# A change to a kernel

A Trainium2 kernel in Tile. Each change is traced through the code before it is run; then its result is given, and at the end why.

## The inputs

From the reference program:

~~~python
D_MODEL = 1024
BATCH = 1
SEQ = 512
DEPTH = 2
CHUNK = 64
GDN_HEADS = 8
GDN_DK = 128
GDN_DV = 128
GDN_CONV = 4
GDN_QK = GDN_HEADS * GDN_DK
GDN_V = GDN_HEADS * GDN_DV
GDN_IN = 2 * GDN_QK + 2 * GDN_V + 2 * GDN_HEADS
GDN_DT_MIN = 1e-3
GDN_DT_MAX = 1e-1
S5_GROUP = 16
S5_GROUPS = D_MODEL // S5_GROUP
S5_STATE = 64
S5_DT_MIN = 1e-3
S5_DT_MAX = 1e-1
D_FF = 11 * D_MODEL // 4
N_EXPERTS = 8
TOP_K = 2
D_FF_EXPERT = D_FF // 2
N_EVEN = (DEPTH + 1) // 2
N_ODD = DEPTH // 2
ALPHA = (2 * DEPTH) ** 0.25
BETA_INIT = (8 * DEPTH) ** -0.25
LN_EPS = 1e-5
NORM_EPS = 1e-6
HEAD_DIM = 64
A_HEADS = 6
A_NOPE = 64
A_ROPE = 32
A_V = 64
Q_LORA = 768
KV_LORA = 256
ROPE_THETA = 10000.0
B_HEADS = 6
DILATED_PATTERNS = ((128, 1), (512, 4), (2048, 16))
C_HEADS = 4
IDX_HEADS = 8
IDX_DIM = 64
TOPK_MAX = 256
Q_BLOCK = 128
A_WIDTH = A_HEADS * A_V
B_WIDTH = B_HEADS * HEAD_DIM
C_WIDTH = C_HEADS * HEAD_DIM
MIX_WIDTH = A_WIDTH + B_WIDTH + C_WIDTH
N_ALIBI = B_HEADS + C_HEADS
def setup_inputs(seed=0):
    out = dict(first_inputs(seed))
    for name, value in second_inputs(seed + 1).items():
        if name != "x":
            out[name + "_2"] = value
    return out
def setup_inputs(seed=0):
    import zlib
    import numpy as np
    out = dict(_drawn_inputs(seed))
    spreads = {}
    factors = {'gdn_norm_g': 6.693,
     's5_lam_re': 8.0,
     's5_lam_im': 3.652,
     's5_log_dt': 3.563,
     's5_b_re': 4.418,
     's5_b_im': 4.339,
     's5_c_re': 4.316,
     's5_c_im': 4.614,
     'moe_b_router': 8.0,
     'b_ada_2': 6.07,
     'q_norm_g_2': 8.0,
     'kv_norm_g_2': 8.0,
     'w_uk_2': 2.756}
    for name, (base, spread) in spreads.items():
        noise = np.random.default_rng([zlib.crc32(name.encode()), seed]).standard_normal(out[name].shape)
        drawn = base * np.exp(spread * noise) if base else spread * noise
        out[name] = jnp.asarray(drawn.astype(out[name].dtype))
    for name, factor in factors.items():
        out[name] = (out[name] * factor).astype(out[name].dtype)
    return out
~~~

## The kernel

This version passes the check below. Parts that the changes do not touch are left out, as marked.

~~~python
import math
from contextlib import ExitStack
import numpy as np
import concourse.bass as bass
import concourse.tile as tile
from concourse import mybir
from concourse._compat import with_exitstack
FT = mybir.dt.float32
FR = mybir.dt.float32r
I32 = mybir.dt.int32
U8 = mybir.dt.uint8
AF = mybir.ActivationFunctionType
OP = mybir.AluOpType
# ... lines 14 to 16 left out
D = 1024
T = 512
# ... lines 19 to 30 left out
class Core:
# ... lines 32 to 46 left out
    def bank(self, tag, name):
        ids = self.groups[tag]
        ids.append(ids.pop(0))
        return self.ps.tile([128, 512], FT, tag=f"b{ids[-1]}", name=name, bufs=1)
    def hi(self, dst, src, **kw):
        return self.nc.scalar.activation(dst, src, AF.Copy, **kw)
    def lo(self, dst, src, hi, eng=None):
        return (eng or self.nc.vector).tensor_tensor(dst, src, hi.bitcast(FT), op=OP.subtract)
    def weights(self, src, k, n, dst=None, pin=False):
# ... lines 56 to 63 left out
        hs, ls = [], []
        for k0 in range(0, k, kp):
# ... lines 66 to 75 left out
            hs.append(h.rearrange("p (k n) -> p k n", n=n))
            ls.append(l.rearrange("p (k n) -> p k n", n=n))
        return Parts(hs, kp), Parts(ls, kp)
    def mm3(self, ps, wh, wl, xh, xl, start, stop):
        mm = self.nc.tensor.matmul
        mm(ps, wh, xh, start=start, stop=False)
        mm(ps, wh, xl, start=False, stop=False)
        mm(ps, wl, xh, start=False, stop=stop)
    def mm3s(self, ps, ah, al, wh, wl, start, stop):
        mm = self.nc.tensor.matmul
        mm(ps, ah, wh, start=start, stop=False)
        mm(ps, ah, wl, start=False, stop=False)
        mm(ps, al, wh, start=False, stop=stop)
# ... lines 89 to 101 left out
    def row(self, ps, col):
        self.nc.tensor.transpose(ps, col.to_broadcast([128, 128]), self.ident)
# ... lines 104 to 115 left out
    def ln_begin(self, pool, tag=None, bufs=1, sq=None):
        if tag:
            t = pool.tile([128, 4, T], FT, tag=tag, name="ln4", bufs=bufs)
            self.acc1, self.acc2, self.sq = t[:, 0], t[:, 1], (t[:, 2], t[:, 3])
        else:
            self.acc1, self.acc2 = (pool.tile([128, T], FT, tag=f"acc{i}", name=f"acc{i}") for i in (1, 2))
            self.sq = sq or [pool.tile([128, T], FT, tag=f"sq{i}", name=f"sq{i}") for i in (0, 1)]
    def ln_add(self, m, last):
# ... lines 124 to 128 left out
        else:
            sq = self.sq() if callable(self.sq) else self.sq[m % 2]
            nc.scalar.activation(sq, r, AF.Square)
            eng = nc.vector if last else nc.gpsimd
            eng.tensor_tensor(self.acc1, self.acc1, r, op=OP.add)
            eng.tensor_tensor(self.acc2, self.acc2, sq, op=OP.add)
    def ln_end(self, g, b, tag="pc", parts=True, each=None, eps=LN_EPS, mod=None, tmp=None):
        nc, sm = self.nc, self.small
        st = self.bank(tag, "lnst")
        for j, a in enumerate((self.acc1, self.acc2)):
# ... lines 139 to 142 left out
        nc.vector.tensor_scalar(mean, st[:, :8], 1.0 / D, None, op0=OP.mult)
# ... lines 144 to 150 left out
        pa = self.bank(tag, "lna")
        pb = self.bank(tag, "lnb")
        for j, p in enumerate((pa, pb)):
# ... lines 154 to 161 left out
        for m in range(10):
            if m < 8:
                order(nc.vector.tensor_tensor(x[:, m], x[:, m], pa, op=OP.mult))
# ... lines 165 to 180 left out
    def gdn(self, dram):
        with ExitStack() as ctx:
            g1 = ctx.enter_context(self.tc.tile_pool(name="g1", bufs=1))
            g2 = ctx.enter_context(self.tc.tile_pool(name="g2", bufs=2))
            self._gdn(g1, g2, dram)
    def _gdn(self, g1, g2, dram):
        nc, tc, A = self.nc, self.tc, self.A
        mm = nc.tensor.matmul
# ... lines 189 to 194 stand in the diff
            nc.sync.dma_start(self.x32[:, k, :], A["xT"][:, k, :])
        alog = g1.tile([128, 2, 8], FT, name="alog")
        nc.gpsimd.dma_start(alog, A["gdn_ad"].rearrange("(o a) h -> o a h", o=1).to_broadcast([128, 2, 8]))
        cw = g1.tile([128, 24, 4], FT, name="cw")
        nc.gpsimd.dma_start(cw, A["conv_w"])
        ng = g1.tile([128, 128], FT, name="ng")
        nc.gpsimd.dma_start(ng, A["gdn_norm_g"].to_broadcast([128, 128]))
        lmask = g1.tile([128, 3, 128], FT, name="lmask")
        nc.gpsimd.dma_start(lmask, A["lmask"])
        eye = g1.tile([64, 16, 16], FT, name="eye")
        nc.gpsimd.dma_start(eye, A["eye16"].rearrange("(o r) c -> o r c", o=1).to_broadcast([64, 16, 16]))
# ... lines 206 to 212 stand in the diff
                mm(pv[:, i, :], self.x32[:, k, i * 128:(i + 1) * 128], wba[:, k, :],
                   start=(k == 0), stop=(k == 7))
        beta = g1.tile([128, 4, 8], FT, name="beta")
        nc.scalar.activation(beta, pv[:, :, 0:8], AF.Sigmoid)
        z = g1.tile([128, 4, 8], FT, name="zz")
        nc.vector.tensor_tensor(z, pv[:, :, 8:16], alog[:, None, 1, :].to_broadcast([128, 4, 8]), op=OP.add)
# ... lines 219 to 232 left out
        for c in (13, 11, 9, 7, 5, 3, 1):
            nc.vector.tensor_tensor(pl, pl, s2, op=OP.mult)
            nc.vector.tensor_scalar(pl, pl, 2.0 / c, None, op0=OP.add)
        nc.vector.tensor_tensor(pl, pl, s, op=OP.mult)
        nc.vector.scalar_tensor_tensor(pl, z, 0.0, pl, op0=OP.max, op1=OP.add)
# ... lines 238 to 244 stand in the diff
        nc.vector.tensor_copy(G.rearrange("p a i h -> p (a i h)"), pg[:, :64])
        ex = g1.tile([128, 3, 4, 8], FT, name="ex")
        nc.scalar.activation(ex[:, 0:2], G, AF.Exp)
        nc.vector.tensor_tensor(z, G[:, 1], G[:, 0], op=OP.subtract)
        nc.scalar.activation(ex[:, 2], z, AF.Exp)
# ... lines 250 to 253 left out
        def project_z(pair):
            w = self.weights(A["w_z"][pair], 8, 256)
            for i in range(4):
                p = self.bank("pp", "pz")[:, :256]
                for k in range(8):
                    a = slice(i * 128, (i + 1) * 128)
                    self.mm3s(p, self.xh[:, k, a], self.xl[:, k, a], w[0][:, k], w[1][:, k], start=(k == 0), stop=(k == 7))
                zt = zall[:, pair, i]
                nc.scalar.activation(zt.rearrange("p h d -> p (h d)"), p, AF.Silu)
                nc.gpsimd.tensor_tensor(zt, zt, ng[:, None, :].to_broadcast([128, 2, 128]), op=OP.mult)
        def project(h):
            w1 = self.weights(A["w_qk"][h], 8, 256)
            w2 = self.weights(A["w_v"][h], 8, 128)
            outs = []
            for j in range(3):
                p = self.bank("pp", "pp")
                wh, wl = (w1, w1, w2)[j]
# ... lines 271 to 277 stand in the diff
                    nc.vector.scalar_tensor_tensor(y[:, t:], p[:, :T - t], c4[:, 3 - t:4 - t], y[:, t:],
                                                   op0=OP.mult, op1=OP.add)
                nc.scalar.activation(y, y, AF.Silu)
                outs.append(y)
            return outs
        def c_(t, i):
            return t[:, i * 128:(i + 1) * 128]
        f4 = lambda t: t.rearrange("p i n -> p (i n)")
# ... lines 286 to 293 stand in the diff
            for i in range(4):
# ... lines 295 to 303 stand in the diff
            ss = sm.tile([128, 8], FT, tag="ss", name="ss")
            nc.vector.tensor_scalar(ss, pss[:, :8], NORM_EPS, None, op0=OP.add)
            rn = o["rn"] = sm.tile([128, 8], FT, tag="rn", name="rn")
            self.rsqrt(rn, ss, 8)
            rk = rn[:, 4:8]
            cols = sm.tile([128, 4, 4], FT, tag="cols", name="cols")
            nc.vector.scalar_tensor_tensor(cols[:, 2], rk, -1.0, beta[:, :, h], op0=OP.mult, op1=OP.mult)
# ... lines 311 to 349 stand in the diff
            yield
        img = [dram.tile([8, 129, 128], FT, name=f"gdn_img{i}") for i in range(3)]
        whole = lambda t, q: t[q, 0:128].rearrange("q s c -> s q c")
        zero = g2.tile([128, 4, 128], FT, tag="LT", name="zero", bufs=4)
        nc.gpsimd.memset(zero, 0.0)
# ... lines 355 to 359 left out
        def invert():
            v = nc.vector
            Lb = g1.tile([64, 16, 16], FT, tag="Lb", name="Lb")
            nc.sync.dma_start(Lb, blocks(img[0]))
            V = g1.tile([64, 16, 16], FT, tag="V", name="V")
            u = g1.tile([64, 16, 16], FT, tag="Vu", name="Vu")
            nc.gpsimd.tensor_copy(V, eye)
            for s in range(15):
                n, m = 15 - s, s + 1
                w = [64, n, m]
                t = u[:, :n, :m]
                v.tensor_tensor(t, Lb[:, s, m:16, None].to_broadcast(w), V[:, s:m, 0:m].to_broadcast(w), op=OP.mult)
                v.tensor_tensor(V[:, m:16, 0:m], V[:, m:16, 0:m], t, op=OP.add)
            Vt = g1.tile([64, 16, 16], FT, tag="Vu", name="Vt")
            nc.gpsimd.tensor_copy(Vt, V.rearrange("p r c -> p c r"))
            D = [g1.tile([128, 8, 128], FT, tag=f"D{i}", name=f"D{i}") for i in (0, 1)]
            for i, t in enumerate((V, Vt)):
                e = (nc.sync, nc.scalar)[i]
                e.dma_start(blocks(img[1 + i]), t)
                e.dma_start(D[i], whole(img[1 + i], slice(0, 8)))
            return D
        def back(h, o, D):
# ... lines 382 to 394 stand in the diff
                    for i in range(4):
                        mm(c_(p, i), Bt[:, i], Pm[:, i], start=True, stop=True)
                    b = Bn if l else big("Bn", 2)
                    nc.vector.tensor_tensor(f4(b), f4(Bn), p, op=OP.add)
                    Bn = b
                    p = self.bank("pc", "ptr")
                    for i in range(4):
                        nc.tensor.transpose(c_(p, i), Bn[:, i], ident)
                    if l == 0:
                        Bt = big("Bt", 2)
                    nc.scalar.activation(f4(Bt), p, AF.Copy)
                else:
                    for i in range(4):
                        mm(c_(p, i), Pm[:, i], Bt[:, i], start=True, stop=True)
                    nc.vector.tensor_tensor(f4(Bt), f4(Bt), p, op=OP.add)
                yield
            p = self.bank("pc", "pw")
            for i in range(4):
                mm(c_(p, i), kb[:, i], Bt[:, i], start=True, stop=True)
            wT = big("Pm", 2)
            nc.scalar.activation(f4(wT), p, AF.Copy, scale=-1.0)
            yield
            S = g2.tile([128, 128], FT, tag="S", name="S")
            junk = g2.tile([128, 128], FT, tag="junk", name="junk")
            ms = sm.tile([128, 4], FT, tag="ms", name="ms")
            oc = big("Bn", 2)
            for i in range(4):
                pn = self.bank("pc", "pn")
                mm(pn[:, :128], Bt[:, i], vb[:, i], start=True, stop=(i == 0))
                if i:
                    mm(pn[:, :128], wT[:, i], S, start=False, stop=True)
                vn = g2.tile([128, 128], FT, tag="vn", name="vn")
                nc.scalar.activation(vn, pn[:, :128], AF.Copy)
                po = self.bank("pc", "po")
                if i:
                    mm(po[:, :128], c_(qT, i), S, start=True, stop=False)
                mm(po[:, :128], QT[:, i], vn, start=(i == 0), stop=True)
                if i < 3:
                    mm(po[:, 128:256], kd[:, i], vn, start=True, stop=True)
# ... lines 434 to 438 left out
                nc.scalar.activation(junk, po[:, :128], AF.Square, accum_out=ms[:, i:i + 1])
                nc.scalar.activation(oc[:, i], po[:, :128], AF.Copy)
                yield
            f = sm.tile([128, 4], FT, tag="f", name="f")
            sq = sm.tile([128, 4], FT, tag="sq4", name="sq4")
            rq = sm.tile([128, 4], FT, tag="rq", name="rq")
            nc.vector.tensor_scalar(rq, rn[:, 0:4], 128.0 ** -0.5, None, op0=OP.mult)
            nc.vector.tensor_tensor(sq, rq, rq, op=OP.mult)
            nc.vector.tensor_tensor(sq, sq, ms, op=OP.mult)
            nc.vector.tensor_scalar(sq, sq, 1.0 / 128, NORM_EPS, op0=OP.mult, op1=OP.add)
            self.rsqrt(f, sq, 4)
            nc.vector.tensor_tensor(f, f, rq, op=OP.mult)
            zt = zall[:, h // 2, :, h % 2, :]
            for i in range(4):
# ... lines 453 to 478 stand in the diff
            for i in range(4):
                nc.tensor.transpose(c_(p, i), zall[:, h // 2, i, h % 2, :], ident)
            self.hi(self.xh[:, h, :], p)
            self.lo(self.xl[:, h, :], p, self.xh[:, h, :])
        self.x32 = self.xp.tile([128, 8, T], FT, tag="x32", name="x32")
        for k in range(8):
            nc.gpsimd.dma_start(self.x32[:, k, :], A["xT"][:, k, :])
        self.acc1, self.acc2 = (g2.tile([128, T], FT, tag=t, name="acc", bufs=4) for t in ("kb", "kd"))
        self.sq = lambda: g2.tile([128, T], FT, tag="vb", name="sq", bufs=4)
        for c in range(4):
            w = self.weights(A["w_o"][c], 8, 256)
            for j in range(2):
                m = 2 * c + j
                p = self.bank("pp", "pout")
# ... lines 493 to 500 left out
    def ffn(self):
        nc, tc, A = self.nc, self.tc, self.A
        with ExitStack() as ctx:
# ... lines 504 to 507 left out
            for hf in range(2):
                hh = f1.tile([128, 11, T], FR, tag="hh", name="hh")
                hl = f1.tile([128, 11, T], FR, tag="hl", name="hl")
                for f in range(11):
                    w = self.weights(A["w_13"][hf * 11 + f], 8, 256)
                    ps = []
                    for j in range(2):
                        p = self.bank("pc", "pf")
                        ms = slice(j * 128, (j + 1) * 128)
                        for k in range(8):
                            self.mm3(p, w[0][:, k, ms], w[1][:, k, ms], self.xh[:, k], self.xl[:, k], k == 0, k == 7)
                        ps.append(p)
# ... lines 520 to 524 left out
                    if hf or f > 1:
                        with tc.high_priority(-100), tc.issue_after(self.ln_last.ins):
                            next(ada, None)
                if hf:
                    self.ln_begin(f1, sq=lambda: f2.tile([128, T], FT, tag="s", name="sq"))
                for m in range(8):
                    w = self.weights(A["w_2"][hf, m], 11, 128)
                    p = self.bank("pp", "pf2")
# ... lines 533 to 538 left out
                    else:
                        with tc.high_priority(-100), tc.issue_after(self.ln_last.ins):
                            next(ada, None)
            self.ln_end(*lg)
    def cmul(self, eng, pool, o, a, b, shape, tag, conj=False):
        t = [pool.tile(list(shape), FT, tag=f"{tag}{i}", name=f"{tag}{i}") for i in range(2)]
# ... lines 545 to 555 left out
    def reduce_by(self, r, n, x, parts):
        for i, c in enumerate(parts):
# ... lines 558 to 575 left out
        v.tensor_tensor(y, y, e.bitcast(FT), op=OP.mult)
    def s5_prep(self, b1, b2):
        nc, tc, A = self.nc, self.tc, self.A
        v, g = nc.vector, nc.gpsimd
        mm = nc.tensor.matmul
# ... lines 581 to 611 left out
        for k in (1, 2, 4):
            sl, one = slice(1, k + 1), slice(k, k + 1)
            w = [128, k, 32]
            self.cmul(v, b2, [ap[:, i, k + 1:2 * k + 1] for i in range(2)], [ap[:, i, sl] for i in range(2)],
                      [ap[:, i, one].to_broadcast(w) for i in range(2)], w, "s5m")
        rv = b1.tile([128, 2, 32, 8], FT, name="s5rv")
        for s in range(8):
            nc.scalar.activation(rv[:, :, :, s], ap[:, :, 7 - s], AF.Copy)
# ... lines 620 to 629 left out
        for B in range(4):
# ... lines 631 to 634 left out
            nc.scalar.activation(tab[:, 2], er[:, q, None].to_broadcast([128, 8, 64]), AF.Copy)
            g.memset(tab[:, 2, :, 0:1], 0.0)
            for k in (1, 2, 4, 8, 16, 32):
                w = [128, 8, k]
                self.cmul(g, b2, [tab[:, i, :, k:2 * k] for i in range(2)], [tab[:, i, :, 0:k] for i in range(2)],
                          [tab[:, i, :, k - 1:k].to_broadcast(w) for i in range(2)], w, "s5m")
# ... lines 641 to 652 left out
        self.cmul(g, b2, [bb[:, 0], bb[:, 1]], [bc[:, 0], bc[:, 1]],
                  [f[i][:, :, None].to_broadcast(w) for i in range(2)], w, "s5m")
        for hb in range(8):
# ... lines 656 to 658 left out
            self.cmul(g, b2, [ca[:, 0], ca[:, 1]],
                      [bc[:, 2 + i, q, None, :].to_broadcast(w) for i in range(2)],
                      [ap[:, i, :, q].rearrange("p t q -> p q t")[:, :, :, None].to_broadcast(w) for i in range(2)],
                      w, "s5m")
            nc.scalar.activation(ca[:, 1], ca[:, 1], AF.Copy, scale=-1.0)
# ... lines 664 to 666 left out
            self.cmul(g, b2, [gg[:, 0], gg[:, 1]], [bb[:, i, q, None, :].to_broadcast(w) for i in range(2)],
                      [rv[:, i, q, :, None].to_broadcast(w) for i in range(2)], w, "s5m")
            gt = b2.tile([128, 4, 2, 128], FT, tag="s5gt", name="s5gt")
            for i in range(2):
                p = self.bank("pt", "pgt")
# ... lines 672 to 674 left out
                nc.scalar.activation(gt[:, :, i], p.rearrange("p (j n) -> p j n", n=128), AF.Copy)
# ... lines 676 to 678 left out
            for i in range(2):
                for m in range(2):
                    r_ = slice(64 * m, 64 * m + 64)
                    nc.scalar.activation(bd[r_, i, :, 16 * m:16 * m + 16], bb[r_, i, q], AF.Copy)
            p = self.bank("pt", "pk")
# ... lines 684 to 689 left out
            nc.scalar.activation(kp[:, 128:], p[:, :128], AF.Copy)
# ... lines 691 to 697 left out
    def s5(self):
        nc, tc, A = self.nc, self.tc, self.A
        v, g = nc.vector, nc.gpsimd
        mm = nc.tensor.matmul
        with ExitStack() as ctx:
            b1 = ctx.enter_context(tc.tile_pool(name="b1", bufs=1))
            b2 = ctx.enter_context(tc.tile_pool(name="b2", bufs=2))
# ... lines 705 to 725 left out
            def project(B):
                for mp in range(2):
                    w = self.weights(A["w_s5"][2 * B + mp], 8, 128)
                    p = self.bank("pp", "pu")
                    for k in range(8):
                        self.mm3(p, w[0][:, k], w[1][:, k], self.xh[:, k], self.xl[:, k], k == 0, k == 7)
                    nc.scalar.activation(u32[:, B, :, mp], p.rearrange("p (j s) -> p s j", s=8), AF.Copy)
            def front(B):
                Gt, Tab = load_in(B)
                un = b2.tile([128, 8, 8, 16], FT, tag="un", name="un", bufs=1)
                for hf in range(2):
                    p = self.bank("pc", "pun")
                    for s in range(4):
                        nc.tensor.transpose(p[:, s * 128:(s + 1) * 128],
                                            u32[:, B, 4 * hf + s].rearrange("p m j -> p (m j)"), ident)
                    nc.scalar.activation(un[:, :, 4 * hf:4 * hf + 4].rearrange("p q s c -> p s q c"),
                                         p.rearrange("p (s q c) -> p s q c", q=8, c=16), AF.Copy)
                U = b2.tile([128, 8, 2, 64], FT, tag="U", name="U")
                for hf in range(2):
                    p = self.bank("pc", "pU")
                    for q in range(4):
                        nc.tensor.transpose(p[:, q * 128:(q + 1) * 128], un[:, 4 * hf + q].rearrange("p s c -> p (s c)"), ident)
                    nc.vector.tensor_copy(U[:, 4 * hf:4 * hf + 4].rearrange("p q m j -> p (q m j)"), p)
                pS = [self.bank("pc", f"pS{i}") for i in range(2)]
                for q in range(8):
                    for i in range(2):
                        for m in range(2):
                            mm(pS[i][64 * m:64 * m + 64, 64 * q:64 * q + 64],
                               Gt[:, q // 4, q % 4, i, 64 * m:64 * m + 64], U[:, q, m],
                               start=True, stop=True, tile_position=(0, 64 * m))
                tb = [Tab[:, i].rearrange("p q j -> p (q j)") for i in range(3)]
                sh = [128, 512]
                V = [b2.tile(sh, FT, tag=f"V{i}", name=f"V{i}", bufs=1) for i in range(2)]
                self.cmul(v, b1, V, pS, tb[:2], sh, "s5v", conj=True)
                for i in range(2):
                    v.tensor_tensor_scan(V[i], tb[2], V[i], 0.0, op0=OP.mult, op1=OP.add)
                Hs = [b2.tile([128, 8, 65], FT, tag=f"Hs{i}", name=f"Hs{i}") for i in range(2)]
                for i in range(2):
                    g.memset(Hs[i][:, :, 0:1], 0.0)
                q3 = lambda t: t.rearrange("p (q j) -> p q j", j=64)
                self.cmul(v, b1, [Hs[i][:, :, 1:65] for i in range(2)], [q3(V[i]) for i in range(2)],
                          [q3(tb[i]) for i in range(2)], [128, 8, 64], "s5v")
                return U, Hs
            def back(B, U, Hs):
                Tt, Ca = load_out(B)
                Yn = b2.tile([128, 8, 8, 16], FT, tag="Yn", name="Yn", bufs=1)
                for hf in range(2):
                    p = self.bank("pc", "pY")
                    for qq in range(4):
                        q = 4 * hf + qq
                        for m in range(2):
                            o = p[64 * m:64 * m + 64, 128 * qq:128 * qq + 128]
                            ks = slice(64 * m, 64 * m + 64)
                            mm(o, U[:, q, m], Tt[:, hf, 2 * qq + m], start=True, stop=False,
                               tile_position=(0, 64 * m))
                            for i in range(2):
                                mm(o, Hs[i][ks, q, 0:64],
                                   Ca[ks, hf, i, qq, 1:9].rearrange("p t c -> p (t c)"),
                                   start=False, stop=(i == 1), tile_position=(64 * m, 64 * m))
                    nc.scalar.activation(Yn[:, :, 4 * hf:4 * hf + 4].rearrange("p t q c -> p q t c"),
                                         p.rearrange("p (q t c) -> p q t c", t=8, c=16), AF.Copy)
                ps = []
                for hf in range(2):
                    p = self.bank("pc", "pYt")
                    for t in range(4):
                        nc.tensor.transpose(p[:, t * 128:(t + 1) * 128], Yn[:, 4 * hf + t].rearrange("p q c -> p (q c)"), ident)
                    ps.append(p.rearrange("p (t m j) -> p t m j", m=2, j=64))
                ys = []
                for m in range(2):
                    mt = 2 * B + m
                    y = b2.tile([128, 64, 8], FT, tag="y", name="y")
                    for hf in range(2):
                        ts_ = slice(4 * hf, 4 * hf + 4)
                        v.scalar_tensor_tensor(y[:, :, ts_].rearrange("p j t -> p t j"), u32[:, B, ts_, m],
                                               dsk[:, mt:mt + 1], ps[hf][:, :, m], op0=OP.mult, op1=OP.add)
                    yf = y.rearrange("p j t -> p (j t)")
                    ys.append(yf)
                hid = u32[:, B].rearrange("p s m j -> p (s m j)")
                for m in range(2):
                    nc.scalar.activation(hid[:, m * T:(m + 1) * T], ys[m], AF.Gelu)
            prev = None
            for B in range(4):
                project(B)
                now = (B,) + front(B)
                for j in range(3 * B, 3 * B + 3):
                    self.ada_sum(b1, j)
                if prev:
                    back(*prev)
                prev = now
            back(*prev)
# ... lines 816 to 820 left out
    def moe(self):
        with ExitStack() as ctx:
            m1 = ctx.enter_context(self.tc.tile_pool(name="m1", bufs=1))
# ... lines 824 to 827 left out
    def _glu(self, m1, m2):
        nc, tc, A = self.nc, self.tc, self.A
        v = nc.vector
        mm = nc.tensor.matmul
        pin = tc.keep_in_program_order
        gr = m2.tile([128, D], FT, tag="y", name="gr")[:6]
# ... lines 834 to 836 left out
        gh = m2.tile([128, D], FR, tag="y", name="gh")[:6]
# ... lines 838 to 840 left out
        self.gb = m1.tile([128, D], FR, tag="gb", name="gb")[:6]
# ... lines 842 to 848 left out
        v.tensor_tensor(dgw[:, :, 128:136], wr, lg[:, :, None].to_broadcast([128, 8, 8]), op=OP.mult)
        red = self.mc.tile([128, 2, 8], FT, name="red")
        v.tensor_reduce(red[:, 0], dgw[:, :, 128:136].rearrange("p k e -> p e k"), op=OP.add, axis=AX.X)
        v.tensor_tensor(wr, wr, lb[:, :, None].to_broadcast([128, 8, 8]), op=OP.mult)
        v.tensor_reduce(red[:, 1], wr.rearrange("p k e -> p e k"), op=OP.add, axis=AX.X)
        p = self.bank("pt", "prb")
# ... lines 855 to 860 left out
        self.s2 = self.bank("pt", "s2")
        s2a = self.s2a = self.mc.tile([128, 4], FT, name="s2a")
        tmp = lambda n: m2.tile([128, T], FT, tag="xg", name=n)
        for m in range(8):
            w = self.weights(A["w_glu"][m], 8, 256)
            ps = []
            for j in range(2):
                p = self.bank("pp", "pglu")
                ms = slice(j * 128, (j + 1) * 128)
                for k in range(8):
                    self.mm3(p, w[0][:, k, ms], w[1][:, k, ms], self.xh[:, k], self.xl[:, k], k == 0, k == 7)
                ps.append(p)
# ... lines 873 to 877 left out
            sq = acc if m == 0 else tmp("sq")
            nc.scalar.activation(sq, r, AF.Square)
            if 0 < m < 7:
                v.tensor_tensor(acc, acc, sq, op=OP.add)
            if m >= 6:
                for i in range(4):
                    j = 4 * (m - 6) + i
                    mm(self.s2[:, j:j + 1], (acc if m == 6 else sq)[:, i * 128:(i + 1) * 128], self.ones[:, :1],
# ... lines 886 to 888 left out
            for hf in range(2):
                p = self.bank("pc", "prn")[:, :274].rearrange("p (i n) -> p i n", n=137)
# ... lines 891 to 893 left out
                nc.scalar.activation(rn[:, 2 * hf:2 * hf + 2, m], p, AF.Copy)
    def _moe(self, m1, m2):
        nc, tc, A = self.nc, self.tc, self.A
        v, g = nc.vector, nc.gpsimd
        mm = nc.tensor.matmul
# ... lines 899 to 903 left out
        bc = lambda t: t[:, :, None].to_broadcast([128, 4, 8])
# ... lines 905 to 914 left out
        pin(v.tensor_reduce(L, rn[:, :, :, 128:137].rearrange("p i m c -> p i c m"), op=OP.add, axis=AX.X))
        mu, va, rs = t4("mu"), t4("va_"), t4("rs")
        ms = mc.tile([128, 4, 2], FT, name="ms_")
        pin(v.tensor_scalar(mu, L[:, :, 8], 1.0 / D, None, op0=OP.mult))
        pin(v.tensor_tensor(va, self.s2[:, 4:8], self.s2a, op=OP.add))
        pin(v.tensor_scalar(ms[:, :, 0], mu, -1.0, None, op0=OP.mult))
        pin(v.tensor_tensor(rs, mu, mu, op=OP.mult))
        pin(v.scalar_tensor_tensor(va, va, 1.0 / D, rs, op0=OP.mult, op1=OP.subtract))
        pin(v.tensor_scalar(va, va, 0.0, LN_EPS, op0=OP.max, op1=OP.add))
        self.rsqrt(rs, va, 4, pin=True)
        pin(v.tensor_tensor(ms[:, :, 1], va, rs, op=OP.mult))
        cols = mc.tile([128, 4, 3, 2], FR, name="ncol")
        pin(v.tensor_copy(cols[:, :, 0], ms))
        pin(v.tensor_tensor(cols[:, :, 1], ms, cols[:, :, 0].bitcast(FT), op=OP.subtract))
        pin(v.tensor_copy(cols[:, :, 2], ms))
# ... lines 930 to 955 left out
        pp = self.bank("pp", "ppos")
# ... lines 957 to 973 left out
        XG = [m1.tile([128, 2, 8, 2, 128], FR, tag="xg0", name="xg")]
# ... lines 975 to 1007 left out
        XG.append(m1.tile([128, 2, 8, 2, 128], FR, tag="xg1", name="xg"))
        after = ExitStack()
# ... lines 1010 to 1103 left out
        def expert(e, blocks, xt, start=None, nxt=None, first=(), then=None, over=False):
# ... lines 1105 to 1158 left out
            for b in blocks:
# ... lines 1160 to 1170 left out
                nc.scalar.activation(y[:, :512], py[b][0], AF.Copy)
# ... lines 1172 to 1177 left out
        def own_y(b):
            return [XG[1][:, a].rearrange("p k b n -> p (k b n)")[:, b * D:(b + 1) * D] for a in range(2)]
        def spill(e):
# ... lines 1181 to 1193 left out
            for i in range(4):
                for j in range(2):
                    d = self.raw.tile([128, 2048], FT, tag="raw", name="yspill")[:, :D]
# ... lines 1197 to 1201 left out
        for e in range(NE):
            if e == NE - 1:
                lo = m1.tile([128, 4, D], FT, tag="xg0", name="ylo")
                hi = [m2.tile([128, D], FT, tag=t, name="yhi") for t in ("y", "y", "xg", "xg")]
# ... lines 1206 to 1231 left out
        y2 = self.xp.tile([128, 4, D], FT, tag="x32", name="y2")
# ... lines 1233 to 1235 left out
        banks = ["pc"] * 4 + ["pp"] * 3 + ["pt"]
# ... lines 1237 to 1250 left out
        pin(v.tensor_scalar(mu, mu, 1.0 / D, None, op0=OP.mult))
        pin(v.tensor_tensor(rs, mu, mu, op=OP.mult))
        pin(v.scalar_tensor_tensor(va, va, 1.0 / D, rs, op0=OP.mult, op1=OP.subtract))
# ... lines 1254 to 1277 left out
    def moe_begin(self, pool, dram):
# ... lines 1279 to 1284 left out
        nc.sync.dma_start(self.rc, A["router_c"].rearrange("(o a) e -> o a e", o=1).to_broadcast([128, 2, 8]))
# ... lines 1286 to 1290 left out
        nc.sync.dma_start(self.iota, A["iota"].to_broadcast([128, 256]))
# ... lines 1292 to 1295 left out
        nc.scalar.activation(self.z1, zero[:, 0:1].bitcast(FT), AF.Copy)
        zy = pool.tile([128, 256], FT, tag="zy", name="zy")
        g.memset(zy, 0.0)
        for e in range(NE):
            g.dma_start(self.y_d[256 * e + 128:256 * e + 256, :].rearrange("p (a n) -> p a n", n=256),
                        zy[:, None, :].to_broadcast([128, 4, 256]))
    def moe_scratch(self, dram):
        self.xn_d = dram.tile([T, D], FT, name="xn_d")
        self.x_d = [dram.tile([128, 8, T], FT, name=f"x_d{i}") for i in range(2)]
        self.y_d = dram.tile([NE * 256, D], FT, name="y_d")
        self.yo_d = dram.tile([256, D], FT, name="yo_d")
# ... lines 1307 to 1311 left out
    def ada(self, pool):
# ... lines 1313 to 1318 left out
        for l in range(2):
            for c in range(6):
                acc = pool.tile([128, T], FT, tag="acc1", name="adaacc")
                for u in range(2):
# ... lines 1323 to 1330 left out
                    if u == 0:
                        yield
                nc.scalar.dma_start(self.ada_d[6 * l + c], acc)
                yield
    def ada_sum(self, pool, j):
# ... lines 1336 to 1342 left out
        p = self.bank("pt", "pada")
# ... lines 1344 to 1349 left out
    def second(self, dram):
        with ExitStack() as ctx:
            s1 = ctx.enter_context(self.tc.tile_pool(name="s1", bufs=1))
# ... lines 1353 to 1372 left out
    def attend(self, s1, h, q, k, rows, vals, bias, scale, pv):
        nc, v = self.nc, self.nc.vector
        kw = {} if rows.stop - rows.start == 128 else dict(tile_position=(rows.start, 0))
        PT = s1.tile([128, 4, T], FT, tag="PT", name="PT", bufs=2)
        for i in range(4):
# ... lines 1378 to 1392 left out
            nc.scalar.activation(dst, src, AF.Copy)
        hs = 64 * (h % 2)
        for j in range(4):
            nc.tensor.matmul(pv[hs:hs + 64, 128 * j:], vals[:, j], PT[:, j, 128 * j:], start=(j == 0), stop=(j == 3),
                             tile_position=(0, hs))
    def _second(self, l, s1):
        nc, tc, A = self.nc, self.tc, self.A
        v, g = nc.vector, nc.gpsimd
        mm = nc.tensor.matmul
# ... lines 1402 to 1409 left out
        def project(w, j):
            p = self.bank("pp", "pp")
            ms = slice(128 * j, 128 * j + 128)
            for k in range(8):
                self.mm3(p, w[0][:, k, ms], w[1][:, k, ms], xh[:, k], xl[:, k], k == 0, k == 7)
            return p
        def natural(w, n, i, kn=4, ah=None, al=None):
            ah, al = (xh, xl) if ah is None else (ah, al)
            p = self.bank("pp", "pn")[:, :n]
# ... lines 1419 to 1425 left out
        for u in range(2):
            w = unit(u)
            for j in range(2):
                nc.scalar.activation(iq[:, 2 * u + j], project(w, j), AF.Copy, scale=0.125)
        p = project(self.weights(A["w2_ik"][l], 8, 128), 0)
        ik = s1.tile([128, T], FT, tag="q", name="ik", bufs=2)
        nc.scalar.activation(ik[0:64], p[0:64], AF.Copy)
# ... lines 1433 to 1438 left out
        for i in range(4):
            p = natural(w, 264, i)
            nc.scalar.activation(vc[:, i], p[:, :256], AF.Copy)
# ... lines 1442 to 1445 left out
        for par in range(2):
            rs = slice(64, 128) if par == 0 else slice(0, 64)
            for t in range(3):
                nc.scalar.activation(K6[rs, 2 * t + par], p[rs], AF.Copy)
# ... lines 1450 to 1472 left out
        for u in range(3):
            w = unit(2 + u)
            for j in range(2):
                t = 2 * u + j
                nc.scalar.activation(X1[:, t], project(w, j), AF.Copy, scale=0.125 if t < 3 else 1.0)
        w = [self.weights(A["w2_nb"][l, u], 4, 384) for u in range(2)]
        for i in range(4):
            nc.scalar.activation(bv[:, i], natural(w, 384, i), AF.Copy)
        cqk = s1.tile([128, 4, T], FT, tag="ic", name="cqk")
        for u in range(2):
            w = unit(5 + u)
            for j in range(2):
                nc.scalar.activation(cqk[:, 2 * u + j], project(w, j), AF.Copy, scale=1.0 if u else 0.125)
        ck = s1.tile([128, 4, T], FR, tag="PT", name="ck", bufs=2)
        w = unit(7)
        cr, sq = [], []
        for j in range(2):
            p = project(w, j)
            t = s1.tile([128, T], FT, tag="s", name="cr", bufs=4)
            nc.scalar.activation(t, p, AF.Copy, scale=self.qg[:, l, 6 + j:7 + j])
            cr.append(t)
            t = s1.tile([128, T], FT, tag="s", name="sq", bufs=4)
            nc.scalar.activation(t, p, AF.Square)
            sq.append(t)
        v.tensor_tensor(sq[0], sq[0], sq[1], op=OP.add)
        R = self.rms_row(sq[0], 256)
# ... lines 1499 to 1503 left out
        for t in range(3):
            p = self.bank("pp", "puk")
            for k in range(2):
                ms = slice(128 * t, 128 * t + 128)
                self.mm3(p, w[0][:, k, ms], w[1][:, k, ms], ck[:, k], ck[:, 2 + k], k == 0, k == 1)
            nc.scalar.activation(K6[0:64, 2 * t], p[0:64], AF.Copy)
# ... lines 1510 to 1512 left out
        for i in range(4):
            nc.scalar.activation(va[:, i], natural([w], 384, i, 2, ck[:, 0:2], ck[:, 2:4]), AF.Copy)
        gt = self.xp.tile([128, 8, T], FT, tag="x32", name="gt")
        def gates(u):
            w = unit(8 + u)
            for j in range(2):
                nc.scalar.activation(gt[:, 2 * u + j], project(w, j), AF.Silu)
# ... lines 1520 to 1552 left out
        for u in range(3):
            w = unit(12 + u)
            for j in range(2):
                t = 2 * u + j
                p = project(w, j)
# ... lines 1558 to 1562 left out
                else:
                    sq = s1.tile([128, T], FT, tag="s", name="sq", bufs=4)
                    nc.scalar.activation(sq, p, AF.Square)
                    v.tensor_tensor(ss, ss, sq, op=OP.add)
# ... lines 1567 to 1569 left out
        for h in range(6):
# ... lines 1571 to 1573 left out
            p = self.bank("pp", "puq")
            ms = slice(128 * (h % 2), 128 * (h % 2) + 128)
            for k in range(6):
                self.mm3(p, w[0][:, k, ms], w[1][:, k, ms], cq[:, 0, k], cq[:, 1, k], k == 0, k == 5)
# ... lines 1578 to 1592 left out
        for c in range(4):
            w = self.weights(A["w2_out"][l, c], 8, 256)
            for j in range(2):
                m = 2 * c + j
                p = project(w, j)
# ... lines 1598 to 1615 left out
        v.tensor_tensor(t[:, 1], b, m[:, 8:16], op=OP.mult)
        v.tensor_tensor(t[:, 1], t[:, 1], m[:, 0:8], op=OP.add)
        return t[:, 0], t[:, 1]
@with_exitstack
def fused_kernel(ctx, tc, A, out, dbg=None, stages=None):
# ... lines 1621 to 1627 stand in the diff
    with tc.tile_pool(name="pr1", bufs=1) as b1, tc.tile_pool(name="pr2", bufs=1) as b2:
        with tc.issue_after(K.ln_last.ins):
            K.s5_prep(b1, b2)
        K.ffn()
    K.dump("xb", K.x32)
    with tc.tile_pool(name="mc", bufs=1) as mc:
        K.moe_begin(mc, dram)
        K.s5()
        K.moe()
    K.dump("xd", K.x32)
    K.groups = dict(pp=[4, 5], sc=[0, 1, 2], tp=[3, 7], pv=[6])
    K.second(dram)
def _layout(v):
# ... lines 1641 to 1649 left out
    qk = np.concatenate([q.reshape(D, 8, 1, 128), k.reshape(D, 8, 1, 128)], axis=2).reshape(D, 2048)
# ... lines 1651 to 1661 left out
    w13 = np.concatenate([v["ffn_w1"][0].reshape(D, 22, 1, 128), v["ffn_w3"][0].reshape(D, 22, 1, 128)], axis=2)
    A["w_13"] = ktile(w13.reshape(D, 2 * FF), 256)
# ... lines 1664 to 1673 left out
    glu = v["s5_w_glu"][0].reshape(D, 2, 8, 128).transpose(0, 2, 1, 3).reshape(D, 2 * D)
# ... lines 1675 to 1677 left out
    for s in range(0, FE, 256):
        e = min(s + 256, FE)
        w = np.concatenate([w1[:, :, s:e], w3[:, :, s:e]], axis=2)
        blocks.append(w.reshape(NE, 2, 4, 128, -1).transpose(0, 1, 3, 2, 4).reshape(NE, -1))
    A["moe13"] = c(np.concatenate(blocks, axis=1))
    w2 = v["moe_w2"][0].reshape(NE, 11, 128, D)
# ... lines 1684 to 1688 left out
    g2, b2 = v["ln_g"][1, 0], v["ln_b"][1, 0]
    A["ln2_rows"] = c(np.stack([g2, b2, g2, b2, g2, b2]))
# ... lines 1691 to 1699 left out
    for l in range(2):
        sizes = (768, 256, 32, 384, 384, 384, 256, 256, 256, 512, 64, 8, 1024)
        cq, ckv, kr, qb, kb, vb, qc, kc, vc, qi, ki, wi, gate = np.split(v["w_in_2"][l], np.cumsum(sizes)[:-1], axis=1)
        stacks["w2_in"].append(ktile(np.concatenate([qi, qb, kb, qc, kc, ckv, gate, cq], axis=1), 256))
        stacks["w2_ik"].append(ktile(np.concatenate([ki, kr, kr[:, swap]], axis=1), 128)[0])
        half = lambda w: w.reshape(2, 4, 128, -1).transpose(0, 2, 1, 3).reshape(2, 128, -1)
        stacks["w2_nc"].append(half(np.concatenate([vc, wi], axis=1)))
        stacks["w2_nb"].append(half(vb))
# ... lines 1708 to 1712 left out
        stacks["w2_uq"].append(ktile(uq.reshape(768, 768), 256))
        stacks["w2_uk"].append(ktile(v["w_uk_2"][l], 384)[0])
        stacks["w2_uv"].append(ktile(v["w_uv_2"][l], 384)[0])
        stacks["w2_out"].append(ktile(v["w_out_2"][l], 256))
# ... lines 1717 to 1722 left out
    cnt = ((d <= 128).astype(f) + (d % 4 == 0) + (d % 16 == 0)) * (d >= 0)
    rows = []
    for h in range(10):
        b = -slopes[h] * d.astype(f)
        if h < 6:
            b = np.where(cnt > 0, b + np.log(np.maximum(cnt, 1.0)), -1e32)
        rows.append(np.where(d >= 0, b, -1e32))
    rows.append(np.where(d >= 0, 0.0, -1e32))
    A["bias"] = c(np.stack(rows).astype(f))
    fr = f(10000.0) ** (-np.arange(0, 32, 2, dtype=f) / f(32))
    ang = np.arange(T, dtype=f)[None, :] * fr[:, None]
    cos, sin = np.cos(ang).astype(f), np.sin(ang).astype(f)
# ... lines 1735 to 1737 left out
    A["rep"] = (p[:, None] % 32 == p[None, :] % 32).astype(f)
    eye = (p[:, None] == p[None, :]).astype(f)
    A["consts"] = c(np.stack([eye, (p[:, None] <= p[None, :]).astype(f), (p[:, None] < p[None, :]).astype(f),
                              np.ones((128, 128), f)], axis=1))
    ms = []
# ... lines 1743 to 1749 stand in the diff
def kernel(**inputs):
    import concourse.bacc as bacc
    from concourse.bass_utils import run_bass_kernel_spmd
    arrays = _layout(inputs)
    nc = bacc.Bacc("TRN2", target_bir_lowering=False, num_devices=1)
    A = {n: nc.dram_tensor(n, a.shape, mybir.dt.from_np(a.dtype), kind="ExternalInput").ap() for n, a in arrays.items()}
    out = nc.dram_tensor("out", (D, T), FT, kind="ExternalOutput").ap()
# ... lines 1757 to 1760 left out
~~~

## The check

Each version is built for the chip and then run in the instruction-level simulator with its race detector on. The run must end, and the outputs must be finite and agree with the reference within bounds. A version can fail by a data race, a semaphore race, a deadlock, NaN or inf, wrong values, a read of memory that it has not written, or a refusal by the build. The simulator fills memory that was never written with NaN and refuses most reads of bytes that still belong to an earlier tile. Tile gives a tile its slot at its first write; tiles of one tag take their slots in the order in which the code first writes them, while other ready work may be reordered; a deadlock over slots is found when the kernel is built.

## Change 1, to the kernel above

~~~diff
--- before.py
+++ after.py
@@ -189,6 +189,7 @@
         sm = self.small
         ident = self.ident
         self.new_x()
+        self.groups = dict(pp=[4, 5], pa=[6, 7], pc=[0, 1, 2, 3])
         wba = g1.tile([128, 8, 16], FT, name="wba")
         nc.sync.dma_start(wba, A["w_ba"])
         for k in range(8):
@@ -206,7 +207,7 @@
         for k in range(8):
             self.hi(self.xh[:, k, :], self.x32[:, k, :])
             self.lo(self.xl[:, k, :], self.x32[:, k, :], self.xh[:, k, :])
-        pba = self.bank("pp", "pba")
+        pba = self.bank("pa", "pba")
         pv = pba[:, :64].rearrange("p (i n) -> p i n", n=16)
         for i in range(4):
             for k in range(8):
@@ -238,7 +239,7 @@
         gg = g1.tile([128, 4, 8], FT, name="gg")
         nc.vector.scalar_tensor_tensor(gg, pl, -1.0, ea[:, None, :].to_broadcast([128, 4, 8]),
                                        op0=OP.mult, op1=OP.mult)
-        pg = self.bank("pp", "pg")
+        pg = self.bank("pa", "pg")
         mm(pg[:, 0:32], self.tri_incl, gg.rearrange("p i h -> p (i h)"), start=True, stop=True)
         mm(pg[:, 32:64], self.ones, gg.rearrange("p i h -> p (i h)"), start=True, stop=True)
         G = g1.tile([128, 2, 4, 8], FT, name="G")
@@ -271,7 +272,7 @@
                 ms = slice(128, 256) if j == 1 else slice(0, 128)
                 for k in range(8):
                     self.mm3(p, wh[:, k, ms], wl[:, k, ms], self.xh[:, k], self.xl[:, k], k == 0, k == 7)
-                y = g2.tile([128, T], FT, tag=f"qkv{j}", name=f"qkv{j}", bufs=(4, 3, 3)[j])
+                y = g2.tile([128, T], FT, tag=f"qkv{j}", name=f"qkv{j}", bufs=(6, 4, 3)[j])
                 c4 = cw[:, 8 * j + h, :]
                 nc.scalar.activation(y, p, AF.Copy, scale=c4[:, 3:4])
                 for t in (1, 2, 3):
@@ -286,8 +287,9 @@
         big = lambda tag, bufs: g2.tile([128, 4, 128], FT, tag=tag, name=tag, bufs=bufs)
         def front(h, qkv, o):
             qT, kT, vT = qkv
-            o["qT"] = qT
-            pr = self.bank("pp", "pr")
+            kb, kd, vb = (big(t, 4) for t in ("kb", "kd", "vb"))
+            o.update(qT=qT, kb=kb, kd=kd, vb=vb)
+            pr = self.bank("pa", "pr")
             for i in range(4):
                 self.row(c_(pr, i), G[:, 0, i, h:h + 1])
             DT = o["QT"] = big("QT", 4)
@@ -295,9 +297,9 @@
                 nc.vector.tensor_scalar(DT[:, i], c_(pr, i), G[:, 0, i, h:h + 1], 0.0, op0=OP.subtract, op1=OP.min)
             nc.scalar.activation(DT, DT, AF.Exp)
             nc.gpsimd.tensor_tensor(DT, DT, self.tri_incl[:, None, :].to_broadcast([128, 4, 128]), op=OP.mult)
-            pss = self.bank("pp", "pss")
+            pss = self.bank("pa", "pss")
             for j, t in enumerate((qT, kT)):
-                sq = g2.tile([128, T], FT, tag="sq", name="sq", bufs=1)
+                sq = f4((kb, kd)[j])
                 nc.scalar.activation(sq, t, AF.Square)
                 for i in range(4):
                     mm(pss[:, 4 * j + i:4 * j + i + 1], c_(sq, i), self.ones[:, :1], start=True, stop=True)
@@ -311,39 +313,37 @@
             nc.vector.tensor_tensor(cols[:, 0], rk, beg[:, :, h], op=OP.mult)
             nc.vector.tensor_tensor(cols[:, 1], rk, kd_c[:, :, h], op=OP.mult)
             yield
-            p = self.bank("pp", "pbr")
+            p = self.bank("pa", "pbr")
             for i in range(4):
                 self.row(c_(p, i), cols[:, 2, i:i + 1])
             LT = o["LT"] = big("LT", 4)
             nc.vector.tensor_tensor(f4(LT), f4(DT), p, op=OP.mult)
-            p = self.bank("pp", "pkk")
+            p = self.bank("pa", "pkk")
             for i in range(4):
                 mm(c_(p, i), c_(kT, i), c_(kT, i), start=True, stop=True)
             for i in range(4):
                 nc.vector.scalar_tensor_tensor(LT[:, i], c_(p, i), rk[:, i:i + 1], LT[:, i], op0=OP.mult, op1=OP.mult)
             nc.sync.dma_start(whole(img[0], slice(4 * (h % 2), 4 * (h % 2) + 4)), LT)
             yield
-            kb, kd, vb = (big(t, 4) for t in ("kb", "kd", "vb"))
-            o.update(kb=kb, kd=kd, vb=vb)
-            p = self.bank("pp", "pnat")
+            p = self.bank("pa", "pnat")
             for i in range(4):
                 nc.tensor.transpose(c_(p, i), c_(kT, i), ident)
             for i in range(4):
                 nc.scalar.activation(kb[:, i], c_(p, i), AF.Copy, scale=cols[:, 0, i:i + 1])
                 nc.vector.tensor_scalar(kd[:, i], c_(p, i), cols[:, 1, i:i + 1], None, op0=OP.mult)
             yield
-            p = self.bank("pp", "pnat")
+            p = self.bank("pa", "pnat")
             for i in range(4):
                 nc.tensor.transpose(c_(p, i), c_(vT, i), ident)
             for i in range(4):
                 nc.scalar.activation(vb[:, i], c_(p, i), AF.Copy, scale=beta[:, i, h:h + 1])
             yield
-            p = self.bank("pp", "pkq")
+            p = self.bank("pa", "pkq")
             for i in range(4):
                 mm(c_(p, i), c_(kT, i), c_(qT, i), start=True, stop=True)
             for i in range(4):
                 nc.vector.scalar_tensor_tensor(DT[:, i], c_(p, i), rk[:, i:i + 1], DT[:, i], op0=OP.mult, op1=OP.mult)
-            p = self.bank("pp", "peg")
+            p = self.bank("pa", "peg")
             for i in range(4):
                 self.row(c_(p, i), eg[:, i, h:h + 1])
             nc.vector.tensor_tensor(qT, qT, p, op=OP.mult)
@@ -382,13 +382,12 @@
             LT, kb, kd, vb, QT, qT, rn = (o[n] for n in ("LT", "kb", "kd", "vb", "QT", "qT", "rn"))
             Bn, Bt = (d[:, 4 * (h % 2):4 * (h % 2) + 4] for d in D)
             for l in range(3):
-                X = big("X", 2)
-                nc.gpsimd.tensor_tensor(X, LT, lmask[:, l, None, :].to_broadcast([128, 4, 128]), op=OP.mult)
                 p = self.bank("pc", "pP")
                 for i in range(4):
-                    mm(c_(p, i), X[:, i], Bn[:, i], start=True, stop=True)
+                    mm(c_(p, i), LT[:, i], Bn[:, i], start=True, stop=True)
                 Pm = big("Pm", 2)
-                nc.scalar.activation(f4(Pm), p, AF.Copy)
+                nc.vector.tensor_tensor(Pm, p.rearrange("p (i n) -> p i n", n=128),
+                                        lmask[:, l, None, :].to_broadcast([128, 4, 128]), op=OP.mult)
                 yield
                 p = self.bank("pc", "pQ")
                 if l < 2:
@@ -453,26 +452,36 @@
                 nc.vector.scalar_tensor_tensor(zt[:, i], oc[:, i], f[:, i:i + 1], zt[:, i],
                                                op0=OP.mult, op1=OP.mult)
             yield
-        def together(gens):
+        def advance(gens, n=None):
             live = list(gens)
-            while live:
-                for g in list(live):
-                    if next(g, self) is self:
-                        live.remove(g)
-        def prepare(pair):
-            hs = (2 * pair, 2 * pair + 1)
-            qkv = [project(h) for h in hs]
+            while live and n != 0:
+                live = [g for g in live if next(g, self) is not self]
+                n = n and n - 1
+        def ahead(pair):
             o = [{}, {}]
-            together([front(h, qkv[j], o[j]) for j, h in enumerate(hs)])
-            return o, invert()
-        now = prepare(0)
-        project_z(0)
+            fronts = [front(2 * pair + j, qkv.pop(2 * pair + j), o[j]) for j in range(2)]
+            for k in range(5):
+                advance(fronts, 1)
+                if k == 1:
+                    ready[pair] = o, invert()
+                yield
+            advance(fronts)
+        ready, qkv = {}, {}
+        def projections(pair):
+            for h in (2 * pair, 2 * pair + 1):
+                qkv[h] = project(h)
+        projections(0)
+        advance([ahead(0)])
+        projections(1)
         for pair in range(4):
-            o, D = now
-            together([back(2 * pair + j, o[j], D) for j in range(2)])
-            if pair < 3:
-                now = prepare(pair + 1)
-                project_z(pair + 1)
+            o, D = ready[pair]
+            backs = [back(2 * pair + j, o[j], D) for j in range(2)]
+            advance(backs + ([ahead(pair + 1)] if pair < 3 else []), 11)
+            if pair < 2:
+                projections(pair + 2)
+            project_z(pair)
+            advance(backs)
+        self.groups = dict(pp=[4, 5, 6], pc=[0, 1, 2, 3], pt=[7])
         self.new_x(want32=False)
         for h in range(8):
             p = self.bank("pc", "pyt")
@@ -1621,7 +1630,6 @@
     K = Core(ctx, tc, A, out, dbg)
     K.setup()
     dram = ctx.enter_context(tc.tile_pool(name="dram", bufs=1, space=DRAM))
-    K.groups = dict(pp=[4, 5, 6], pc=[0, 1, 2, 3], pt=[7])
     K.gdn(dram)
     K.dump("xa", K.x32)
     K.s5_scratch(dram)
@@ -1743,7 +1751,7 @@
     for l in range(4, 7):
         b = 1 << l
         s, t = p[:, None], p[None, :]
-        ms.append(((s // (2 * b) == t // (2 * b)) & ((s // b) % 2 == 0) & ((t // b) % 2 == 1)).astype(f))
+        ms.append(((s // (2 * b) == t // (2 * b)) & ((s // b) % 2 == 1) & ((t // b) % 2 == 0)).astype(f))
     A["lmask"] = c(np.stack(ms, axis=1))
     A["eye16"] = np.eye(16, dtype=f)
     return A
~~~

### Trace

**Step 1. The diff, in order.**
- Line 192: `self.groups = dict(pp=[4, 5], pa=[6, 7], pc=[0, 1, 2, 3])` is set inside `_gdn`.
- `pba`, `pg`: bank tag goes from `pp` to `pa`.
- `qkv` tiles: bufs go from (4, 3, 3) to (6, 4, 3).
- `front`: kb, kd and vb are taken at the start; its banks come from `pa`; `sq` becomes `f4((kb, kd)[j])`, and the tag `sq` goes.
- `back`: X and its gpsimd product go; the matmul takes `LT` whole, and the mask is applied by VectorE from PSUM into Pm.
- Driver: `advance`, `ahead`, `ready`, `projections`; fronts of pair+1 run between backs of pair. The old groups `pp`, `pc` and `pt` return at the end.
- `fused_kernel`: the groups line goes.
- `_layout`: lmask selects odd s-block, even t-block.

**Step 2. Is the masked product the same number?** Before, P[t,n] = sum over s of LT[s,t]·mask[s,t]·Bn[s,n], with mask at s even, t odd, in one pair of b-blocks. Bn at level l is block diagonal with b = 16, 32, 64, because `D` is loaded by `whole(img[1 + i], ...)` from images holding 16-blocks, and each level with l < 2 adds the next off-diagonal blocks. So s and n share a b-block. Now the full LT is contracted, and P[t,n] is kept where t is odd and n even. For n even in a pair, only s in n's block contributes, so s is even in that pair: the same terms. The partition of `p` is t, and the new lmask has its first index (partition) odd and its second even. For l = 0, t = 16..31 with n = 0..15 is kept; for l = 2, t = 64..127 with n = 0..63. LT's diagonal adds only inside t's own block, which the mask drops. The sum is equal, and LT is finite because its exponent passes `op1=OP.min` with 0.0.

**Step 3. Is the new VectorE instruction legal?** It has one PSUM input, `p.rearrange("p (i n) -> p i n", n=128)`, and one SBUF input, lmask broadcast to [128,4,128]. The Trainium skill (PSUM) allows a VectorE instruction at most one tensor input from PSUM. The output is fp32 SBUF. GpSimd, which cannot reach PSUM, has no part.

**Step 4. Squares in kb and kd.** For j = 0, `activation(sq, t, AF.Square)` fills all 512 columns of kb, and four matmuls read them; j = 1 does so in kd. In the third stage the ACT and VectorE writes to kb[:, i] and kd[:, i] replace them. Both accesses go through the same tile, so the write-after-read is tracked. All four i are rewritten before `back` reads kb. First writes run kb, kd per head, in code order. vb is written in the fourth stage.

**Step 5. Do the generators line up?** `front` yields five times: after cols, LT, kb/kd, vb, qT. `ahead` advances once per k = 0..4, calls `invert()` at k = 1 after both LT DMAs are issued, then exhausts the fronts on its sixth resume. `advance` with n=None keeps None, since `n and n - 1` is None; 11 counts to 0. `back` yields 2×3 for the levels, one for wT, four for the chunks: 11. Then come f and zt. After 11 rounds the chunks are issued; `project_z(pair)` writes zall[:, pair]; `advance(backs)` then reads zt. The writer precedes the reader. Lines 434 to 438 are left out; only a hidden yield there could shift this count.

**Step 6. D has bufs=1. Does invert(pair+1) collide with backs(pair)?** Round 1: backs issue pP from `Bn` in D; ahead does k = 0. Round 2: backs issue `mm(c_(p, i), Bt[:, i], Pm[:, i])`, add Bn into `big("Bn", 2)` and set `Bt = big("Bt", 2)`; D is then dead. ahead is last in the list, so its `invert()` at k = 1 comes after both backs. The reads of old D precede the new D's write in code order, so no slot cycle starts there. img tiles are DRAM tiles and are tracked too.

**Step 7. Slots at their peak.**
- q: at `projections(2)` pairs 0, 1 and 2 are live, six tiles against 6. Pair 1 repeats it with 1, 2, 3.
- k: pair 0 is finished and ahead(1) completed in code order, so 4 suffice.
- v: h5 is the sixth tile and needs h2's or h3's front to have passed vb; ahead(1) was issued before.
- kb, kd, vb, QT: two pairs, four slots.
- LT: `zero`, pair 0, then pair 1; the fourth pair tile reuses `zero`, read only by the image clearing.
- Bn, Bt, Pm: used only by backs, two heads, as in code order.

**Step 8. The tile `rn`.** It is made with `tag="rn"` and no bufs, from `self.small`. Formerly two lived at once. Now pair+1's rn is written in round 1, while `rn[:, 0:4]` of pair is read after round 11, so four are live. With two slots, front(1) would stall until back(0) ends; back(0) needs project_z(0), behind h5's v projection, which needs front(1): a cycle. The pool's bufs stands in lines 32 to 46, which are left out, so this stays open. `cols` and `ss` die within the front, and `ms`, `f`, `rq` belong to backs alone.

**Step 9. Banks.** pa alternates b6, b7: pba b6, pg b7, pr b6, pss b7, pr b6, and so on; each is written and drained before the next user of its tag in code order. pp holds projections and project_z on b4, b5. pc holds the backs: pn, po for two heads take four banks. No `pt` is asked for in the printed part of `_gdn`. Removing the outer groups line leaves `setup` as before, since that line stood after `K.setup()`. The old groups are back before `pyt` and `pout`, and b-tags carry over, so releases order reuse.

**Step 10. Space.** q adds 2 tiles and k 1, 6 KiB per partition; `sq` (1) and X (2) give back 6 KiB. The sum is unchanged.

**Step 11. Weighing.** Algebra, engine rules, generator order, zall and D ordering close on printed lines. The remaining exposure is a slot cycle on `rn` if the small pool has only two buffers, decided by unseen lines. The riskiest visible new access is invert's overwrite of single-buffered D, closed by `b = Bn if l else big("Bn", 2)` and `Bt = big("Bt", 2)` in round 2. The version is expected to pass; a deadlock is the alternative.

Verdict before the run: it passes the check (chance of passing: 72 in 100).

### Result

The version passed the check.

## Why change 1 passed

A near version read memory that it had not written, or went out of bounds:

~~~text
RuntimeError: Attempt to read data for sbuf tensor zall_202 (id: 28) accessed memory that's potentially conflicting with
  - x32_83 (line 113, id: 7)
~~~

From that version to this one:

~~~diff
--- before.py
+++ after.py
@@ -476,8 +476,10 @@
         for pair in range(4):
             o, D = ready[pair]
-            advance([back(2 * pair + j, o[j], D) for j in range(2)] + ([ahead(pair + 1)] if pair < 3 else []))
+            backs = [back(2 * pair + j, o[j], D) for j in range(2)]
+            advance(backs + ([ahead(pair + 1)] if pair < 3 else []), 11)
             if pair < 2:
                 projections(pair + 2)
             project_z(pair)
+            advance(backs)
         self.groups = dict(pp=[4, 5, 6], pc=[0, 1, 2, 3], pt=[7])
         self.new_x(want32=False)
~~~

The easiest place to break was `zall`, which moves behind the backs. After its eleven yields, `back` computes `f` and multiplies `zt[:, i]` in place, so it reads `zall[:, pair]`. The only printed writer before that is `project_z(pair)`, first through `nc.scalar.activation(zt.rearrange(...), p, AF.Silu)`.

In the passing version `advance(backs + ..., 11)` stops each `back` at the yield of its last chunk: two per level for three levels, one after `wT`, four chunks. `project_z(pair)` is then traced, and `advance(backs)` runs the multiplication and the twelfth yield.

The near version had no count. `advance` ran the backs to their end, so the `zt` multiplication was traced before `project_z(pair)`, and nothing could order it after a write that came later in the code. Its message names a read of `zall` whose bytes conflict with `x32`, an earlier tile. That fits a read before the first `Silu` write, likely in the first pair; the message does not name the instruction.

The rule comes from the code's order and the stated checker rule that most reads of an earlier tile's bytes are refused. The other risks close too: `Bt = big("Bt", 2)` leaves D unread before `invert()` refills it, and the mask moved to P selects the same terms.

On a chip. No chip run of this version is shown, and a pass in the simulator leaves that open.

The trace in hindsight. The forecast was right. Step 5 decided it: eleven rounds, then `project_z(pair)`, then the rest. Step 11 ranked D as the riskiest visible access; the near run broke on `zall`.

Step 7 is false in "pairs 0, 1 and 2 are live, six tiles": the last read of pair 0's `qT` is in its fourth chunk, issued in the eleven rounds before `projections(2)`, so code order needs four; six allow overlap.

Step 8 is false in "back(0) needs project_z(0)" as the reason `rn` stays held: its last read is `tensor_scalar(rq, rn[:, 0:4], ...)`, which does not read `zt`, so that cycle does not close. Its buffer count rested on left-out lines; the pass shows no deadlock over it. Step 5's doubt about a hidden yield is not settled by the pass: a further yield in the chunks would only stop the backs earlier, still before `zt` is read.

To carry over. When a generator is advanced by a fixed count so that a producer can be issued in between, count its yields up to the first read of the produced tile and check that the producer is called before that resume.
